# A change to a kernel

A Trainium2 kernel in Tile. Each change is traced through the code before it is run; then its result is given, and at the end why.

## The inputs

From the reference program:

~~~python
D_MODEL = 1024
BATCH = 1
SEQ = 512
DEPTH = 1
MEM_LEN = 256
HEAD_DIM = 64
MIX_WIDTH = D_MODEL
DA_WIDTH = MIX_WIDTH // 2
SB_WIDTH = MIX_WIDTH - DA_WIDTH
DA_HEADS = DA_WIDTH // (2 * HEAD_DIM)
DA_V = 2 * HEAD_DIM
SB_HEADS = SB_WIDTH // HEAD_DIM
DA_Q_COLS = DA_HEADS * 2 * HEAD_DIM
DA_K_COLS = DA_HEADS * 2 * HEAD_DIM
DA_V_COLS = DA_HEADS * DA_V
SB_COLS = SB_HEADS * HEAD_DIM
IN_COLS = DA_Q_COLS + DA_K_COLS + DA_V_COLS + 3 * SB_COLS
ROT_DIM = HEAD_DIM // 4
ROPE_THETA = 500000.0
X_HEADS = 4
X_HEAD_DIM = D_MODEL // X_HEADS
D_FF = 4 * D_MODEL
Q_BLOCK = 128
EPS = 1e-6
kernel_name = "hybrid_diffattn_stickbreaking_block"
_drawn_inputs = setup_inputs
def setup_inputs(seed: int = 0) -> dict:
    key = jax.random.key(seed)
    ks = jax.random.split(key, 24)
    f32 = jnp.float32
    def w(k, shape, fan_in):
        return jax.random.normal(k, shape, f32) * (fan_in ** -0.5)
    def gain(k, shape):
        return 1.0 + 0.02 * jax.random.normal(k, shape, f32)
    L = DEPTH
    return {
        "x": jax.random.normal(ks[0], (BATCH, SEQ, D_MODEL), f32),
        "mem": jax.random.normal(ks[1], (BATCH, MEM_LEN, D_MODEL), f32),
        "positions": jnp.broadcast_to(jnp.arange(SEQ, dtype=jnp.int32), (BATCH, SEQ)),
        "g_mix": gain(ks[2], (L, D_MODEL)),
        "w_in": w(ks[3], (L, D_MODEL, IN_COLS), D_MODEL),
        "lambda_q1": 0.1 * jax.random.normal(ks[4], (L, HEAD_DIM), f32),
        "lambda_k1": 0.1 * jax.random.normal(ks[5], (L, HEAD_DIM), f32),
        "lambda_q2": 0.1 * jax.random.normal(ks[6], (L, HEAD_DIM), f32),
        "lambda_k2": 0.1 * jax.random.normal(ks[7], (L, HEAD_DIM), f32),
        "g_subln": gain(ks[8], (L, DA_V)),
        "w_out": w(ks[9], (L, MIX_WIDTH, D_MODEL), MIX_WIDTH),
        "g_cross": gain(ks[10], (L, D_MODEL)),
        "g_mem": gain(ks[11], (L, D_MODEL)),
        "w_xq": w(ks[12], (L, D_MODEL, D_MODEL), D_MODEL),
        "w_xkv": w(ks[13], (L, D_MODEL, 2 * D_MODEL), D_MODEL),
        "w_xo": w(ks[14], (L, D_MODEL, D_MODEL), D_MODEL),
        "g_mlp": gain(ks[15], (L, D_MODEL)),
        "w_up": w(ks[16], (L, D_MODEL, D_FF), D_MODEL),
        "w_down": w(ks[17], (L, D_FF, D_MODEL), D_FF),
        "g_final": gain(ks[18], (D_MODEL,)),
    }
def setup_inputs(seed=0):
    import zlib
    import numpy as np
    out = dict(_drawn_inputs(seed))
    spreads = {}
    factors = {'g_mix': 2.69,
     'lambda_k1': 3.531,
     'lambda_q2': 3.749,
     'g_subln': 5.441,
     'g_cross': 8.0,
     'g_mem': 8.0,
     'g_mlp': 10.093,
     'g_final': 8.541}
    for name, (base, spread) in spreads.items():
        noise = np.random.default_rng([zlib.crc32(name.encode()), seed]).standard_normal(out[name].shape)
        drawn = base * np.exp(spread * noise) if base else spread * noise
        out[name] = __import__('jax').numpy.asarray(drawn.astype(out[name].dtype))
    for name, factor in factors.items():
        out[name] = (out[name] * factor).astype(out[name].dtype)
    return out
~~~

## The kernel

This version passes the check below. Parts that the changes do not touch are left out, as marked.

~~~python
import math
from contextlib import ExitStack
import concourse.bass as bass
import concourse.tile as tile
from concourse import mybir
from concourse.masks import make_identity
from concourse._compat import with_exitstack
F32 = mybir.dt.float32
F32R = mybir.dt.float32r
BF16 = mybir.dt.bfloat16
I32 = mybir.dt.int32
AF = mybir.ActivationFunctionType
ALU = mybir.AluOpType
AX = mybir.AxisListType
P = 128
S = 512
D = 1024
M = 256
NEG = -1e30
EPS = 1e-6
LAM_INIT = 0.8 - 0.6 * math.exp(-0.3 * 0)
TWO_PI = 6.2831853071795864769252867665590057683943
FREQ = [1.0, 0.1939227432012558, 0.03760603070259094, 0.007292664609849453,
        0.0014142135623842478, 0.00027424818836152554, 5.3182957344688475e-05,
        1.0313385246263351e-05]
def two_pi_parts(bits, n):
    from decimal import Decimal, getcontext
    getcontext().prec = 60
    rest = Decimal("6.28318530717958647692528676655900576839433879875021164194988918")
    parts = []
    for _ in range(n):
        e = math.frexp(float(rest))[1]
        unit = Decimal(2) ** (e - bits)
        q = (rest / unit).to_integral_value(rounding="ROUND_DOWN") * unit
        parts.append(float(q))
        rest -= q
    return parts
@with_exitstack
def tile_decoder_layer(
    ctx: ExitStack,
    tc: tile.TileContext,
    x: bass.AP,
    mem: bass.AP,
    positions: bass.AP,
    g_mix: bass.AP,
    w_in: bass.AP,
    lambda_q1: bass.AP,
    lambda_k1: bass.AP,
    lambda_q2: bass.AP,
    lambda_k2: bass.AP,
    g_subln: bass.AP,
    w_out: bass.AP,
    g_cross: bass.AP,
    g_mem: bass.AP,
    w_xq: bass.AP,
    w_xkv: bass.AP,
    w_xo: bass.AP,
    g_mlp: bass.AP,
    w_up: bass.AP,
    w_down: bass.AP,
    g_final: bass.AP,
    out: bass.AP,
):
    nc = tc.nc
    x, mem, out = x[0], mem[0], out[0]
    w_in, w_out, w_xq, w_xkv, w_xo, w_up, w_down = (
        w[0].rearrange("(c p) n -> p c n", p=P)
        for w in (w_in, w_out, w_xq, w_xkv, w_xo, w_up, w_down)
    )
    cp = ctx.enter_context(tc.tile_pool(name="cp", bufs=1))
    wp = ctx.enter_context(tc.tile_pool(name="wp", bufs=3))
    psum = ExitStack()
    pp = psum.enter_context(tc.tile_pool(name="pp", bufs=1, space=bass.MemoryType.PSUM))
    def mm3(o, l, r, first, last):
        nc.tensor.matmul(o, l[0], r[0], start=first, stop=False)
        nc.tensor.matmul(o, l[0], r[1], start=False, stop=False)
        nc.tensor.matmul(o, l[1], r[0], start=False, stop=last)
    def split(hi, lo, src, scale=1.0, eng=None):
        if isinstance(scale, float):
            nc.scalar.activation(hi, src, AF.Copy, bias=0.0, scale=scale)
        else:
            nc.scalar.activation(hi, src, AF.Identity, bias=0.0, scale=scale)
        if isinstance(scale, float) and scale == 1.0:
            (eng or nc.vector).tensor_tensor(lo, src, hi.bitcast(F32), ALU.subtract)
        else:
            nc.vector.scalar_tensor_tensor(lo, src, scale, hi.bitcast(F32), ALU.mult, ALU.subtract)
    stream, loaded, taken = [], [], [0]
    def want(w, c0, n, k0, kn, dst=None):
        stream.append((w[:, k0:k0 + kn, c0:c0 + n], [P, kn, n], dst))
    def fetch(n):
        while len(loaded) < min(len(stream), n):
            src, shape, dst = stream[len(loaded)]
            raw = wp.tile(shape, F32, tag="raw", name="raw")
            nc.sync.dma_start(raw, src)
            if dst is None:
                dst = [wp.tile(shape, F32R, tag=n, name=n) for n in ("hi", "lo")]
            split(dst[0], dst[1], raw)
            loaded.append(dst)
    def take(ahead=2):
        fetch(taken[0] + 1 + ahead)
        taken[0] += 1
        return loaded[taken[0] - 1]
    def proj_n(act, o, n, last=8, ahead=2):
        whi, wlo = take(ahead)
        for c in range(8):
            if c == last:
                yield None
            mm3(o, (whi[:, c, :], wlo[:, c, :]), (act[0][:, c, :n], act[1][:, c, :n]), c == 0, c == 7)
            yield 1.3e-3 * n
    def run(g):
        for _ in g:
            pass
    def rsqrt(pool, v, n, name, eng=None):
        y = pool.tile([P, n], F32, tag=name, name=name)
        t = pool.tile([P, n], F32, tag=name + "_t", name=name + "_t")
        eng = eng or nc.vector
        eng.tensor_scalar(y.bitcast(I32), v.bitcast(I32), -0.5, float(0x5F3759DF), ALU.mult, ALU.add)
        for _ in range(3):
            eng.tensor_tensor(t, y, y, ALU.mult)
            if eng is nc.vector:
                eng.scalar_tensor_tensor(t, t, -0.5, v, ALU.mult, ALU.mult)
                eng.scalar_tensor_tensor(y, t, 1.5, y, ALU.add, ALU.mult)
            else:
                eng.tensor_tensor(t, t, v, ALU.mult)
                eng.tensor_scalar(t, t, -0.5, 1.5, ALU.mult, ALU.add)
                eng.tensor_tensor(y, t, y, ALU.mult)
        return y
    def mm_tile():
        return pp.tile([P, S], F32, tag="mm", bufs=2, name="mm")
    def sc_tile():
        return pp.tile([P, 2, S], F32, tag="sc", bufs=1, name="sc")
    def tr_tile():
        return pp.tile([P, S], F32, tag="tr", bufs=2, name="tr")
    def av_tile():
        return pp.tile([P, S], F32, tag="av", bufs=2, name="av")
    def want_v(c0):
        for k in range(2):
            want(w_in, c0, 256, 4 * k, 4)
    def want_k_da(h):
        want(w_in, 512 + P * h, P, 0, 8)
    def want_qk_sb(g):
        for j in range(2):
            want(w_in, 1536 + 512 * j + P * g, P, 0, 8)
# ... lines 144 to 159 left out
    for n in range(8):
        want(w_xkv, n * P, P, 0, 8)
    def want_xv(hf):
        for k in range(4):
            want(w_xkv, D + hf * 512, 512, 2 * k, 2)
    def want_n(w, n0, n1):
        for n in range(n0, n1):
            want(w, n * P, P, 0, 8)
    def want_down(q, hf, dst=None):
        for k in range(4):
            want(w_down, hf * 512, 512, 8 * q + 2 * k, 2,
                 None if dst is None else [d[:, 2 * k:2 * k + 2, :] for d in dst])
    want_n(w_xq, 0, 6)
    want_xv(0)
    want_n(w_xq, 6, 8)
    want_xv(1)
    want_n(w_xo, 0, 8)
    want_n(w_up, 0, 8)
    ident = cp.tile([P, P], F32, name="ident")
    make_identity(nc, ident)
    identb = cp.tile([P, P], BF16, name="identb")
    make_identity(nc, identb)
    ones = cp.tile([P, P], F32, name="ones")
    nc.vector.memset(ones, 1.0)
    zero = cp.tile([P, 1], F32, name="zero")
    nc.vector.memset(zero, 0.0)
    masks = []
    for i in range(2):
        m = cp.tile([P, P], BF16, name=f"mask{i}")
        nc.gpsimd.memset(m, 0.0)
        nc.gpsimd.affine_select(m, m, pattern=[[-1, P]], compare_op=ALU.is_ge, fill=NEG,
                                base=-i, channel_multiplier=1)
        masks.append(m)
    gcol = cp.tile([P, 33], F32, name="gcol")
    warm = cp.tile([P, 1], F32, name="warm")
    nc.scalar.activation(warm, zero, AF.Copy, bias=0.0, scale=1.0)
    A = [cp.tile([P, 8, S], F32R, name=f"a{i}") for i in range(2)]
    R = cp.tile([P, 8, S], F32, name="resid")
    for q in range(4):
        if q < 3:
            want_n(w_up, 8 * (q + 1), 8 * (q + 2))
        want_down(q, 0)
        want_down(q, 1, None if q < 3 else A)
    att = ExitStack()
    rs = cp.tile([P, 4], F32, name="rs")
    rs8 = cp.tile([P, 4], F32, name="rs8")
    nrs8 = cp.tile([P, 4], F32, name="nrs8")
    neglam = cp.tile([P, 1], F32, name="neglam")
    qp = att.enter_context(tc.tile_pool(name="qp", bufs=2))
    tabs = [qp.tile([P, S], F32, name=n, bufs=1) for n in ("cosb", "sinb", "rsb")]
    def q_tiles():
        return [qp.tile([P, S], F32R, tag=f"q{h}", bufs=4, name=f"q{h}") for h in range(2)]
    def k_tiles():
        return [qp.tile([P, S], F32R, tag=f"k{h}", bufs=3, name=f"k{h}") for h in range(3)]
    own = [slice(0, 64), slice(64, 128)]
    def put_q(q, src, scale=1.0):
        for h in range(2):
            split(q[h][own[h], :], q[h][own[1 - h], :], src[own[h], :], scale)
    def put_k(k, src):
        for h in range(2):
            split(k[h][own[h], :], k[2][own[h], :], src[own[h], :])
        for h in range(2):
            nc.scalar.copy(k[h][own[1 - h], :], src[own[h], :])
    shuffle = list(range(8, 16)) + list(range(8)) + list(range(16, 32))
    def rope(ps):
        sh = qp.tile([P, S], F32, tag="sh", name="sh")
        nc.vector.stream_shuffle(sh, ps, shuffle)
        t = qp.tile([P, S], F32, tag="rt", name="rt")
        nc.vector.tensor_tensor(t, ps, tabs[0], ALU.mult)
        nc.gpsimd.tensor_tensor(sh, sh, tabs[1], ALU.mult)
        nc.vector.tensor_tensor(t, t, sh, ALU.add)
        return t
    def k_da(k):
        ps = mm_tile()
        yield from proj_n(A, ps, S)
        put_k(k, rope(ps))
    def qk_sb(q, k):
        ps = mm_tile()
        yield from proj_n(A, ps, S)
        put_q(q, ps)
        ps = mm_tile()
        yield from proj_n(A, ps, S)
        t = qp.tile([P, S], F32, tag="rt", name="rt")
        nc.vector.tensor_tensor(t, ps, tabs[2], ALU.mult)
        put_k(k, t)
    def v_proj(put):
        wt = [take(1), take(1)]
        for t2 in range(2):
            ps = mm_tile().rearrange("p (t n) -> p t n", t=2)
            for tt in range(2):
                t = 2 * t2 + tt
                tok = slice(t * P, (t + 1) * P)
                for c in range(8):
                    hi, lo = wt[c // 4]
                    mm3(ps[:, tt, :], (A[0][:, c, tok], A[1][:, c, tok]),
                        (hi[:, c % 4, :], lo[:, c % 4, :]), c == 0, c == 7)
                    yield 0.33
            for tt in range(2):
                put(2 * t2 + tt, ps[:, tt, :])
    def va_proj(v):
        yield from v_proj(lambda t, ps: split(v[:, 0, t, :], v[:, 1, t, :], ps, rs[:, t:t + 1]))
    def vb_proj(v):
        yield from v_proj(lambda t, ps: split(
            v[:, t, :, 0:64], v[:, t, :, 64:128], ps.rearrange("p (h d) -> p h d", h=4), rs[:, t:t + 1]))
    def va_tile():
        return qp.tile([P, 2, 4, 256], F32R, tag="v", bufs=3, name="va")
    def vb_tile():
        return qp.tile([P, 4, 4, P], F32R, tag="v", bufs=3, name="vb")
    class Filler:
        def __init__(self):
            self.items, self.due, self.unit = [], 0.0, 0
        def add(self, not_before, gen):
            self.items.append((not_before, gen))
        def run(self, us):
            self.due += us
            while self.due > 0 and self.items and self.items[0][0] <= self.unit:
                cost = next(self.items[0][1], None)
                if cost is None:
                    self.items.pop(0)
                else:
                    self.due -= cost
            self.due = min(self.due, 0.0)
        def drain(self):
            while self.items:
                self.run(1.0)
    class Mixer:
        def __init__(self, u, qk, v):
            self.u, self.qk, self.v, self.da = u, qk, v, u < 4
            self.w, self.es = [], {}
        def scores(self, i):
# ... lines 290 to 299 left out
            e = at.tile([P, 2, S], F32, tag="e", name="e")
            self.e = e
            if self.da:
                nmax = at.tile([P, 2], F32, tag="nmax", name="nmax")
                nc.vector.tensor_reduce(nmax, sc[:, :, :n], AX.X, ALU.max, negate=True)
                es = at.tile([P, 2], F32, tag="es", name="es")
# ... lines 306 to 313 left out
            else:
                for h in range(2):
                    om = at.tile([P, S], F32, tag="om", name="om")
# ... lines 317 to 322 left out
        def transpose(self, i):
            if not self.w:
                for _ in range(1 if self.da else 2):
                    w = [at.tile([P, 13, P], F32R, tag=f"wt{j}", name=f"wt{j}") for j in range(2)]
                    for a in w:
                        nc.gpsimd.memset(a[:, 11, :].bitcast(F32), 0.0)
                    self.w.append(w)
            for h, w in enumerate(self.w):
                tr = tr_tile().rearrange("p (j q) -> p j q", j=4)
                for j in range(i + 1):
                    nc.tensor.transpose(tr[:, j, :], self.es[i][:, h, j * P:(j + 1) * P], ident)
                blocks = slice(i, 4 * i + 1, 3)
                split(w[0][:, blocks, :], w[1][:, blocks, :], tr[:, :i + 1, :])
        def step(self, i):
            self.scores(i)
            self.es[i] = self.e
        def apply(self):
            if self.da:
# ... lines 341 to 347 left out
                self.sq = at.tile([P, S], F32, tag="sq", bufs=1, name="sq")
# ... lines 349 to 351 left out
            for h in range(2):
# ... lines 353 to 359 left out
                half = qp.tile([64, S], F32, tag="sh", name="half")
                nc.scalar.copy(half, o[64:128, :])
                nc.vector.tensor_tensor(R[h * 64:(h + 1) * 64, 4 + g, :], o[0:64, :], half, ALU.add)
        def norm1(self):
            if not self.da:
                return
            tr = tr_tile().rearrange("p (t n) -> p t n", t=4)
            for t in range(4):
                nc.tensor.matmul(tr[:, t, :], self.sq[:, t * P:(t + 1) * P], ones, start=True, stop=True)
            ms = at.tile([P, 4], F32, tag="ms", name="ms")
            nc.vector.tensor_scalar(ms, tr[:, :, 0], 1.0 / P, EPS, ALU.mult, ALU.add)
            ro = rsqrt(at, ms, 4, "rso", eng=nc.gpsimd)
            self.rb = at.tile([P, 4, P], F32, tag="rb", bufs=1, name="rb")
            nc.vector.tensor_copy(self.rb, ro.unsqueeze(2).broadcast_to([P, 4, P]))
        def norm2(self):
            if not self.da:
                return
            tr = tr_tile()
            for t in range(4):
                nc.tensor.transpose(tr[:, t * P:(t + 1) * P], self.rb[:, t, :], ident)
            rbt = at.tile([P, S], F32, tag="sq", bufs=1, name="rbt")
            nc.scalar.copy(rbt, tr)
            nc.vector.scalar_tensor_tensor(R[:, self.u, :], self.o, gcol[:, 32:33], rbt, ALU.mult, ALU.mult)
    def by_key(w, j):
        b0 = 11 if j == 3 else 4 * j
        n = 2 if j == 3 else 4 - j
        return w[:, b0:b0 + n, :].rearrange("p b q -> p (b q)"), slice(S - n * P, S)
    def put_out(n, ps):
        tr = tr_tile()
        for t in range(4):
            nc.tensor.transpose(tr[:, t * P:(t + 1) * P], xr[n // 2][:, t, (n % 2) * P:(n % 2 + 1) * P], ident)
        nc.scalar.copy(R[:, n, :], tr)
        nc.vector.tensor_tensor(R[:, n, :], ps, R[:, n, :], ALU.add)
        split(B[0][:, n, :], B[1][:, n, :], R[:, n, :], gcol[:, 8 + n:9 + n])
        sq = ssacc if n == 0 else xp.tile([P, S], F32, tag="sqx", bufs=2, name="sqx")
        nc.scalar.activation(sq, R[:, n, :], AF.Square, bias=0.0, scale=1.0)
        if n:
            nc.vector.tensor_tensor(ssacc, ssacc, sq, ALU.add)
    def out_first(n):
        outs[n] = (mm_tile(), None)
        g = proj_n(A, outs[n][0], S, last=7, ahead=2 - n)
        outs[n] = (outs[n][0], g)
        for c, cost in enumerate(g):
            if cost is None:
                return
            assert c < 6 or ready
            yield cost
    PE = mybir.EngineType.PE
    ACT, DVE = mybir.EngineType.Activation, mybir.EngineType.DVE
    order = ExitStack()
    order.enter_context(tc.manual_schedule(engines={PE, ACT, DVE}))
    outs, ready = {}, []
    st = ExitStack()
    sp = st.enter_context(tc.tile_pool(name="st", bufs=1))
    xt = [sp.tile([P, 4, 256], F32, name=f"x{c}") for c in range(4)]
    gm = sp.tile([8, P], F32, name="gm")
    nc.scalar.dma_start(gm, g_mix[0].rearrange("(c p) -> c p", p=P))
    grow = sp.tile([25, P], F32, name="grow")
# ... lines 418 to 420 left out
    def load_x(c):
        nc.sync.dma_start(xt[c], x[:, c * 256:(c + 1) * 256].rearrange("(t p) d -> p t d", p=P))
    pos_i = sp.tile([P, 4], I32, name="pos_i")
    nc.gpsimd.dma_start(pos_i, positions[0].rearrange("(t p) -> p t", p=P))
    lv = sp.tile([P, 4, 64], F32, name="lv")
# ... lines 426 to 431 left out
    ss4 = sp.tile([P, 4, 4], F32, name="ss4")
    def first_chunk(c):
        ps = mm_tile() if c % 2 else tr_tile()
        for t in range(4):
            nc.tensor.transpose(ps[:, t * P:(t + 1) * P], xt[c // 2][:, t, (c % 2) * P:(c % 2 + 1) * P], ident)
        split(A[0][:, c, :], A[1][:, c, :], ps, gcol[:, c:c + 1])
    def first_mm(w, c):
        for h in range(4):
            col = slice(h * P, (h + 1) * P)
            mm3(q_ps[h], (w[0][:, c % 2, col], w[1][:, c % 2, col]), (A[0][:, c, :], A[1][:, c, :]), c == 0, c == 7)
    def squares(c):
        junk = sp.tile([P, 4, 256], F32, tag="junk", bufs=2, name="junk")
        nc.scalar.activation(junk, xt[c], AF.Square, bias=0.0, scale=1.0)
        nc.vector.tensor_reduce(ss4[:, c, :], junk, AX.X, ALU.add)
    wps = mm_tile()
    for _ in range(34):
        nc.tensor.matmul(wps[:, :P], identb, identb, start=True, stop=True)
    load_x(0)
    tr = tr_tile()
# ... lines 451 to 474 left out
    ss = sp.tile([P, 4], F32, name="ss")
# ... lines 476 to 484 left out
    freq = sp.tile([P, 8], F32, name="freq")
    for i, f in enumerate(FREQ):
        nc.gpsimd.memset(freq[:, i:i + 1], f)
    pos = sp.tile([P, 4], F32, name="pos")
    nc.gpsimd.tensor_copy(pos, pos_i)
    ang = sp.tile([P, 4, 8], F32, name="ang")
    nc.gpsimd.tensor_tensor(ang, pos.unsqueeze(2).broadcast_to([P, 4, 8]),
                            freq.unsqueeze(1).broadcast_to([P, 4, 8]), ALU.mult)
    kk = sp.tile([P, 4, 8], F32, name="kk")
    kp = sp.tile([P, 4, 8], F32, name="kp")
# ... lines 495 to 501 left out
    anc = sp.tile([P, 4, 8], F32, name="anc")
# ... lines 503 to 506 left out
    sn = sp.tile([P, 4, 8], F32, name="sn")
    cs = sp.tile([P, 4, 8], F32, name="cs")
    nc.scalar.activation(sn, ang, AF.Sin, bias=0.0, scale=1.0)
    nc.scalar.activation(cs, anc, AF.Sin, bias=0.0, scale=1.0)
# ... lines 511 to 513 left out
    ctok = sp.tile([P, 4, P], F32, name="ctok")
    stok = sp.tile([P, 4, P], F32, name="stok")
    rtok = sp.tile([P, 4, P], F32, name="rtok")
# ... lines 517 to 519 left out
    for half in (0, 64):
# ... lines 521 to 525 left out
    ps = mm_tile()
    g = proj_n(A, ps, S)
    for _ in range(3):
        next(g)
    for src, dst in zip((ctok, stok, rtok), tabs):
        tr = tr_tile()
# ... lines 532 to 538 left out
    lp = sp.tile([P, 2, 64], F32, name="lp")
    nc.vector.tensor_tensor(lp, lv[:, 0:4:2, :], lv[:, 1:4:2, :], ALU.mult)
    ls = sp.tile([P, 2], F32, name="ls")
    nc.vector.tensor_reduce(ls, lp, AX.X, ALU.add)
    nc.scalar.activation(ls, ls, AF.Exp, bias=0.0, scale=1.0)
# ... lines 544 to 546 left out
    at = att.enter_context(tc.tile_pool(name="at", bufs=2, reuse_waits="tile"))
    excl = [at.tile([P, S + 1], F32, name=f"excl{i}", bufs=1) for i in range(2)]
# ... lines 549 to 551 left out
    order.enter_context(tc.manual_schedule(engines={PE}))
    def add_qk(u):
        def gen():
            ks[u] = k_tiles()
            if u < 4:
                yield from k_da(ks[u])
            else:
                qs[u] = q_tiles()
                yield from qk_sb(qs[u], ks[u])
        fill.add(max(0, u - 2), gen())
    def add_v(vs, g, tile_of, proj):
        def gen():
            vs[g] = tile_of()
            yield from proj(vs[g])
        fill.add(0, gen())
    add_qk(1)
    add_v(va, 0, va_tile, va_proj)
# ... lines 569 to 576 left out
    add_v(vb, 1, vb_tile, vb_proj)
    fill.run(10.4)
    budget = [12.2, 12.2, 12.4, 13.4, 13.4, 13.4, 13.4, 4.5]
    prev = None
    for u in range(8):
        if u == 7:
            fill.drain()
            for c in range(6):
                split(A[0][:, c, :], A[1][:, c, :], R[:, c, :], eng=nc.gpsimd)
            fill.add(7, out_first(0))
            fill.add(7, out_first(1))
        fill.unit = u
        m = Mixer(u, (qs[u], ks[u]), None)
        blocks = [0, 1, 2, 3] if u < 7 else [3, 2, 1, 0]
        for n, i in enumerate(blocks):
            m.step(i)
            if u == 0 and 1 <= n < 3:
                put_q(qs[n + 1], rope(q_ps[n + 1]), 0.125)
            if n == 2 and prev:
                prev.norm1()
            fill.run(budget[u] / 8)
            if n == 0 and prev:
                prev.transpose(3)
            if n == 1 and prev:
                prev.v = (va if prev.da else vb)[prev.u // 2 % 2]
                prev.apply()
            if n:
                m.transpose(blocks[n - 1])
            if n == 1 and u == 7:
                split(A[0][:, 6, :], A[1][:, 6, :], R[:, 6, :])
                ready.append(6)
            fill.run(budget[u] / 8)
            if n == 3 and prev:
                prev.norm2()
        prev = m
    fill.run(1.0)
    prev.transpose(0)
    fill.run(0.7)
    prev.v = vb[1]
    prev.apply()
    split(A[0][:, 7, :], A[1][:, 7, :], R[:, 7, :])
    fill.drain()
    att.close()
    order.close()
    ctx.enter_context(tc.manual_schedule(engines={PE, ACT, DVE}))
    bp = ctx.enter_context(tc.tile_pool(name="bp", bufs=1, reuse_waits="tile"))
    B = [bp.tile([P, 8, S], F32R, name=f"b{i}") for i in range(2)]
    rx = bp.tile([P, 4], F32, name="rx")
    nrx = bp.tile([P, 4], F32, name="nrx")
    cross = ExitStack()
    xp = cross.enter_context(tc.tile_pool(name="xp", bufs=1, reuse_waits="tile"))
    ssacc = xp.tile([P, S], F32, name="ssacc")
    xr = {}
    mg = [xp.tile([P, 8, M], F32R, name=f"mg{i}") for i in range(2)]
    mt = [xp.tile([P, D], F32, tag="ex", bufs=2, name="mt") for _ in range(2)]
    for m in range(2):
        nc.sync.dma_start(mt[m], mem[m * P:(m + 1) * P, :])
    sm = xp.tile([P, 2], F32, name="sm")
    def mem_norm():
        for m in range(2):
            junk = xp.tile([P, D], F32, tag="pt0", bufs=2, name="junkm")
            nc.scalar.activation(junk, mt[m], AF.Square, bias=0.0, scale=1.0, accum_out=sm[:, m:m + 1])
        nc.gpsimd.tensor_scalar(sm, sm, 1.0 / D, EPS, ALU.mult, ALU.add)
        rm = rsqrt(xp, sm, 2, "rsm", eng=nc.gpsimd)
        for m in range(2):
            nc.gpsimd.tensor_scalar(mt[m], mt[m], rm[:, m:m + 1], None, ALU.mult)
    def mem_transpose(c):
        tr = tr_tile().rearrange("p (c m) -> p c m", c=2)
        for cc in range(2):
            for m in range(2):
                nc.tensor.transpose(tr[:, cc, m * P:(m + 1) * P], mt[m][:, (c + cc) * P:(c + cc + 1) * P], ident)
        for cc in range(2):
            split(mg[0][:, c + cc, :], mg[1][:, c + cc, :], tr[:, cc, :], gcol[:, 16 + c + cc:17 + c + cc])
    for n in range(8):
        if n % 2 == 0:
            xr[n // 2] = xp.tile([P, 4, 256], F32, tag="xr", bufs=2, name="xr")
            nc.sync.dma_start(xr[n // 2], x[:, n * P:(n + 2) * P].rearrange("(t p) d -> p t d", p=P))
        if n < 2:
            ps, g = outs[n]
            run(g)
        else:
            ps = mm_tile()
            run(proj_n(A, ps, S))
        put_out(n, ps)
        if n == 1:
# ... lines 662 to 664 left out
    kx = [xp.tile([P, 8, M], F32R, name=f"kx{i}") for i in range(2)]
    vx = [xp.tile([P, 2, D], F32R, name=f"vx{i}") for i in range(2)]
    for n in range(8):
        ps = mm_tile()
        run(proj_n(mg, ps[:, :M], M))
        split(kx[0][:, n, :], kx[1][:, n, :], ps[:, :M])
        if n == 1:
            tr = tr_tile().rearrange("p (t n) -> p t n", t=4)
            for t in range(4):
                nc.tensor.matmul(tr[:, t, :], ssacc[:, t * P:(t + 1) * P], ones, start=True, stop=True)
            ms = xp.tile([P, 4], F32, name="msx")
            nc.vector.tensor_scalar(ms, tr[:, :, 0], 1.0 / D, EPS, ALU.mult, ALU.add)
            r = rsqrt(xp, ms, 4, "rsh", eng=nc.gpsimd)
            nc.gpsimd.tensor_scalar(rx, r, 1.0 / 16, None, ALU.mult)
            nc.gpsimd.tensor_scalar(nrx, r, -1.0 / 16, None, ALU.mult)
    def xq(n):
        ps = mm_tile()
        run(proj_n(B, ps, S))
        split(A[0][:, n, :], A[1][:, n, :], ps)
    pv = {}
    def xv(hf, k):
        if k == 0:
            pv[hf] = [mm_tile(), mm_tile()]
        hi, lo = take()
        for m in range(2):
            tok = slice(m * P, (m + 1) * P)
            for c in range(2):
                mm3(pv[hf][m], (mg[0][:, 2 * k + c, tok], mg[1][:, 2 * k + c, tok]),
                    (hi[:, c, :], lo[:, c, :]), k == 0 and c == 0, k == 3 and c == 1)
        if k == 3:
            for m in range(2):
                cols = slice(hf * 512, (hf + 1) * 512)
                split(vx[0][:, m, cols], vx[1][:, m, cols], pv[hf][m])
    xe, pts = {}, {}
    def xscores(h):
        sc = sc_tile().rearrange("p b (t m) -> p (b t) m", t=2)
# ... lines 701 to 706 left out
        bias = xp.tile([P, 4], F32, tag="bias", bufs=2, name="bias")
        nc.vector.tensor_reduce(bias, sc, AX.X, ALU.max)
        nc.vector.tensor_tensor(bias, bias, nrx, ALU.mult)
        e = xp.tile([P, 4, M], F32, tag="ex", bufs=2, name="ex")
        es = xp.tile([P, 4], F32, tag="esx", bufs=2, name="esx")
        for t in range(4):
            nc.scalar.activation(e[:, t, :], sc[:, t, :], AF.Exp, bias=bias[:, t:t + 1],
                                 scale=rx[:, t:t + 1], accum_out=es[:, t:t + 1])
        xe[h] = e, es
    def xnorm(h):
        e, es = xe[h]
        nc.vector.reciprocal(es, es)
        nc.vector.tensor_tensor(e, e, es.unsqueeze(2).broadcast_to([P, 4, M]), ALU.mult)
    def xtranspose(h):
        pt = pts[h] = [xp.tile([P, 2, S], F32R, tag=f"pt{i}", bufs=2, name=f"pt{i}") for i in range(2)]
        for m in range(2):
            tr = tr_tile()
            for t in range(4):
                nc.tensor.transpose(tr[:, t * P:(t + 1) * P], xe[h][0][:, t, m * P:(m + 1) * P], ident)
            split(pt[0][:, m, :], pt[1][:, m, :], tr)
    def xapply(h):
        pt = pts[h]
        for c in range(2):
            ch = 2 * h + c
            o = av_tile()
            for m in range(2):
                mm3(o, (vx[0][:, m, ch * P:(ch + 1) * P], vx[1][:, m, ch * P:(ch + 1) * P]),
                    (pt[0][:, m, :], pt[1][:, m, :]), m == 0, m == 1)
            split(B[0][:, ch, :], B[1][:, ch, :], o)
    for n in range(4):
        xq(n)
# ... lines 738 to 763 left out
    xnorm(3)
    xv(1, 2)
    xtranspose(3)
    xv(1, 3)
    xapply(2)
    xapply(3)
    for n in range(8):
        ps = mm_tile()
        outs[n] = (ps, proj_n(B, ps, S, last=6, ahead=1 if n == 1 else 2))
        if n == 1:
            for k in range(2):
                for cost in outs[k][1]:
                    if cost is None:
                        break
        if n >= 1:
            for k in ((0, 1) if n == 1 else (n,)):
                ps, g = outs[k]
                run(g)
                nc.vector.tensor_tensor(R[:, k, :], ps, R[:, k, :], ALU.add)
                split(A[0][:, k, :], A[1][:, k, :], R[:, k, :], gcol[:, 24 + k:25 + k])
    cross.close()
    psum.close()
    pq = ctx.enter_context(tc.tile_pool(name="pq", bufs=1, space=bass.MemoryType.PSUM, reuse_waits="tile"))
    ml = ctx.enter_context(tc.tile_pool(name="ml", bufs=1, reuse_waits="tile"))
    C = [ml.tile([P, 8, S], F32R, name=f"c{i}") for i in range(2)]
    acc = ml.tile([P, 4, D], F32, name="acc")
    gf = ml.tile([P, D], F32, name="gf")
    nc.sync.dma_start(gf, g_final.unsqueeze(0).broadcast_to([P, D]))
    r2 = ml.tile([P, 4], F32, name="r2")
    def up_tile():
        return pq.tile([P, S], F32, tag="up", bufs=2, name="up")
    def put_up(f, dst, ps):
        t = ml.tile([P, S], F32, tag="relu", bufs=2, name="relu")
        nc.scalar.activation(t, ps, AF.Relu, bias=0.0, scale=1.0)
        nc.vector.tensor_tensor(t, t, t, ALU.mult)
        split(dst[0][:, f, :], dst[1][:, f, :], t)
    def up(f, dst):
        ps = up_tile()
        run(proj_n(A, ps, S))
        put_up(f, dst, ps)
    def dn_tile():
        return pq.tile([P, S], F32, tag="dn", bufs=6, name="dn")
    def add_down(t, hf, ps):
        a = acc[:, t, hf * 512:(hf + 1) * 512]
        nc.vector.scalar_tensor_tensor(a, ps, r2[:, t:t + 1], a, ALU.mult, ALU.add)
    def down(hf, src):
        ps = [dn_tile() for _ in range(4)]
        for k in range(4):
            hi, lo = take()
            for t in range(4):
                tok = slice(t * P, (t + 1) * P)
                for c in range(2):
                    f = 2 * k + c
                    mm3(ps[t], (src[0][:, f, tok], src[1][:, f, tok]), (hi[:, c, :], lo[:, c, :]),
                        f == 0, f == 7)
        for t in range(4):
            add_down(t, hf, ps[t])
    ups = [up_tile() for _ in range(2)]
    gens = [proj_n(A, ps, S, last=7, ahead=2 - f) for f, ps in enumerate(ups)]
    for g in gens:
        for cost in g:
            if cost is None:
                break
    for f in range(2):
        run(gens[f])
        put_up(f, B, ups[f])
    ss = ml.tile([P, 4], F32, name="ssh")
    for f in range(2, 8):
        if 2 <= f < 6:
            t = f - 2
            for hf in range(2):
                tr = dn_tile()
                for c in range(4):
                    nc.tensor.transpose(tr[:, c * P:(c + 1) * P], R[:, 4 * hf + c, t * P:(t + 1) * P], ident)
                nc.scalar.copy(acc[:, t, hf * 512:(hf + 1) * 512], tr)
            junk = ml.tile([P, D], F32, tag="junk", name="junkh")
            nc.scalar.activation(junk, acc[:, t, :], AF.Square, bias=0.0, scale=1.0, accum_out=ss[:, t:t + 1])
        up(f, B)
    nc.gpsimd.tensor_scalar(ss, ss, 1.0 / D, EPS, ALU.mult, ALU.add)
    r = rsqrt(ml, ss, 4, "rsm2", eng=nc.gpsimd)
    nc.gpsimd.tensor_tensor(r2, r, r, ALU.mult)
    bufs = [B, C]
    for q in range(4):
        if q < 3:
            for f in range(8):
                up(f, bufs[(q + 1) % 2])
        down(0, bufs[q % 2])
        if q < 3:
            down(1, bufs[q % 2])
    src = bufs[1]
    for k in range(4):
        take()
    for t in range(4):
        tok = slice(t * P, (t + 1) * P)
        ps = dn_tile()
        for f in range(8):
            mm3(ps, (src[0][:, f, tok], src[1][:, f, tok]), (A[0][:, f, :], A[1][:, f, :]), f == 0, f == 7)
        add_down(t, 1, ps)
        fs = ml.tile([P, 1], F32, tag="fs", bufs=2, name="fs")
        junk = ml.tile([P, D], F32, tag="junk", name="junko")
        nc.scalar.activation(junk, acc[:, t, :], AF.Square, bias=0.0, scale=1.0, accum_out=fs)
        nc.vector.tensor_scalar(fs, fs, 1.0 / D, EPS, ALU.mult, ALU.add)
        r = rsqrt(ml, fs, 1, "rsf")
        o = ml.tile([P, D], F32, tag="o", bufs=2, name="o")
        nc.vector.scalar_tensor_tensor(o, acc[:, t, :], r, gf, ALU.mult, ALU.mult)
        nc.sync.dma_start(out[tok, :], o)
_INS = ["x", "mem", "positions", "g_mix", "w_in", "lambda_q1", "lambda_k1", "lambda_q2", "lambda_k2",
        "g_subln", "w_out", "g_cross", "g_mem", "w_xq", "w_xkv", "w_xo", "g_mlp", "w_up", "w_down",
        "g_final"]
_OUTS = [((1, 512, 1024), "float32")]
def kernel(**inputs):
    import numpy as _np
    import concourse.bacc as _bacc
    import concourse.tile as _tile
    from concourse import mybir as _mybir
    from concourse.bass_utils import run_bass_kernel_spmd as _run
    nc = _bacc.Bacc("TRN2", target_bir_lowering=False, num_devices=1)
    arrays, args = {}, []
    for name in _INS:
        a = _np.ascontiguousarray(inputs[name])
        arrays[f"in_{name}_dram"] = a
        args.append(nc.dram_tensor(f"in_{name}_dram", a.shape, _mybir.dt.from_np(a.dtype), kind="ExternalInput").ap())
    for i, (shape, dtype) in enumerate(_OUTS):
        dt = _mybir.dt.from_np(_np.dtype(dtype))
        args.append(nc.dram_tensor(f"out_{i}_dram", shape, dt, kind="ExternalOutput").ap())
    with _tile.TileContext(nc) as tc:
        tile_decoder_layer(tc, *args)
    r = _run(nc, [arrays], core_ids=[0])
    got = tuple(r.results[0][f"out_{i}_dram"] for i in range(len(_OUTS)))
    return got[0]
~~~

## The check

Each version is built for the chip and then run in the instruction-level simulator with its race detector on. The run must end, and the outputs must be finite and agree with the reference within bounds. A version can fail by a data race, a semaphore race, a deadlock, NaN or inf, wrong values, a read of memory that it has not written, or a refusal by the build. The simulator fills memory that was never written with NaN and refuses most reads of bytes that still belong to an earlier tile. Tile gives a tile its slot at its first write; tiles of one tag take their slots in the order in which the code first writes them, while other ready work may be reordered; a deadlock over slots is found when the kernel is built.

## Change 1, to the kernel above

~~~diff
--- before.py
+++ after.py
@@ -1,3 +1,4 @@
+import itertools
 import math
 from contextlib import ExitStack
 import concourse.bass as bass
@@ -17,6 +18,7 @@
 D = 1024
 M = 256
 NEG = -1e30
+DOWN = (0, 2, 1, 3)
 EPS = 1e-6
 LAM_INIT = 0.8 - 0.6 * math.exp(-0.3 * 0)
 TWO_PI = 6.2831853071795864769252867665590057683943
@@ -69,8 +71,7 @@
     )
     cp = ctx.enter_context(tc.tile_pool(name="cp", bufs=1))
     wp = ctx.enter_context(tc.tile_pool(name="wp", bufs=3))
-    psum = ExitStack()
-    pp = psum.enter_context(tc.tile_pool(name="pp", bufs=1, space=bass.MemoryType.PSUM))
+    pp = ctx.enter_context(tc.tile_pool(name="pp", bufs=1, space=bass.MemoryType.PSUM))
     def mm3(o, l, r, first, last):
         nc.tensor.matmul(o, l[0], r[0], start=first, stop=False)
         nc.tensor.matmul(o, l[0], r[1], start=False, stop=False)
@@ -85,17 +86,20 @@
         else:
             nc.vector.scalar_tensor_tensor(lo, src, scale, hi.bitcast(F32), ALU.mult, ALU.subtract)
     stream, loaded, taken = [], [], [0]
+    def load(src, pool=wp, tag="raw", **kw):
+        raw = pool.tile(src.shape, F32, tag=tag, name=tag, **kw)
+        nc.sync.dma_start(raw, src)
+        return raw
+    def parts(raw, dst=None):
+        if dst is None:
+            dst = [wp.tile(raw.shape, F32R, tag=n, name=n) for n in ("hi", "lo")]
+        split(dst[0], dst[1], raw)
+        return dst
     def want(w, c0, n, k0, kn, dst=None):
-        stream.append((w[:, k0:k0 + kn, c0:c0 + n], [P, kn, n], dst))
+        stream.append(lambda: parts(load(w[:, k0:k0 + kn, c0:c0 + n]), dst))
     def fetch(n):
         while len(loaded) < min(len(stream), n):
-            src, shape, dst = stream[len(loaded)]
-            raw = wp.tile(shape, F32, tag="raw", name="raw")
-            nc.sync.dma_start(raw, src)
-            if dst is None:
-                dst = [wp.tile(shape, F32R, tag=n, name=n) for n in ("hi", "lo")]
-            split(dst[0], dst[1], raw)
-            loaded.append(dst)
+            loaded.append(stream[len(loaded)]())
     def take(ahead=2):
         fetch(taken[0] + 1 + ahead)
         taken[0] += 1
@@ -166,7 +170,7 @@
         for n in range(n0, n1):
             want(w, n * P, P, 0, 8)
     def want_down(q, hf, dst=None):
-        for k in range(4):
+        for k in DOWN:
             want(w_down, hf * 512, 512, 8 * q + 2 * k, 2,
                  None if dst is None else [d[:, 2 * k:2 * k + 2, :] for d in dst])
     want_n(w_xq, 0, 6)
@@ -174,7 +178,6 @@
     want_n(w_xq, 6, 8)
     want_xv(1)
     want_n(w_xo, 0, 8)
-    want_n(w_up, 0, 8)
     ident = cp.tile([P, P], F32, name="ident")
     make_identity(nc, ident)
     identb = cp.tile([P, P], BF16, name="identb")
@@ -195,11 +198,6 @@
     nc.scalar.activation(warm, zero, AF.Copy, bias=0.0, scale=1.0)
     A = [cp.tile([P, 8, S], F32R, name=f"a{i}") for i in range(2)]
     R = cp.tile([P, 8, S], F32, name="resid")
-    for q in range(4):
-        if q < 3:
-            want_n(w_up, 8 * (q + 1), 8 * (q + 2))
-        want_down(q, 0)
-        want_down(q, 1, None if q < 3 else A)
     att = ExitStack()
     rs = cp.tile([P, 4], F32, name="rs")
     rs8 = cp.tile([P, 4], F32, name="rs8")
@@ -767,6 +765,93 @@
     xv(1, 3)
     xapply(2)
     xapply(3)
+    cross.close()
+    ml = ctx.enter_context(tc.tile_pool(name="ml", bufs=1, reuse_waits="tile"))
+    H = [[b[:, 0:4, :] for b in B], [b[:, 4:8, :] for b in B],
+         [ml.tile([P, 4, S], F32R, name=f"h{i}") for i in range(2)]]
+    T = [[ml.tile([P, 4, 256], F32R, name=f"t{j}{i}") for i in range(2)] for j in range(3)]
+    acc = ml.tile([P, 4, D], F32, name="acc")
+    gf = ml.tile([P, D], F32, name="gf")
+    nc.sync.dma_start(gf, g_final.unsqueeze(0).broadcast_to([P, D]))
+    r2 = ml.tile([P, 4], F32, name="r2")
+    ss = ml.tile([P, 4], F32, name="ssh")
+    def up_items(q, g):
+        blk = {}
+        c0 = q * 1024 + g * 256
+        def block(i, j, **kw):
+            c = c0 + 512 * i
+            return load(w_up[:, 4 * j:4 * j + 4, c:c + 256], **kw)
+        def p1():
+            blk[11] = block(0, 0, pool=ml, tag="blk", bufs=4)
+            return parts(blk[11])
+        def p5():
+            blk[21] = block(1, 0, pool=ml, tag="blk", bufs=4)
+            blk[22] = block(1, 1)
+            blk["s"] = wp.tile([P, 4, 256], F32, tag="raw", name="s")
+            nc.vector.tensor_tensor(blk["s"], blk[21], blk[22], ALU.add)
+            return parts(blk["s"])
+        def p2():
+            blk[12] = block(0, 1)
+            return parts(blk[12])
+        def p6():
+            nc.vector.tensor_tensor(blk["s"], blk["s"], blk[11], ALU.subtract)
+            return parts(blk["s"])
+        def p3():
+            nc.vector.tensor_tensor(blk[12], blk[12], blk["s"], ALU.subtract)
+            return parts(blk[12])
+        def p4():
+            return parts(blk[22])
+        def p7():
+            nc.vector.tensor_tensor(blk[11], blk[11], blk[21], ALU.subtract)
+            return parts(blk[11])
+        return [p1, p5, p2, p6, p3, p4, p7]
+    def weave(a, b):
+        return [x for pair in itertools.zip_longest(a, b) for x in pair if x is not None]
+    def up_steps(u):
+        return [("U", u, i) for i in range(7)]
+    def down_steps(q):
+        return [("D", q, i) for i in range(8)]
+    steps = up_steps(0) + up_steps(1)
+    for q in range(3):
+        steps += weave(up_steps(2 * q + 2), down_steps(q)) + up_steps(2 * q + 3)
+    steps += down_steps(3)
+    items = {}
+    for kind, n, i in steps:
+        if kind == "U":
+            if i == 0:
+                items[n] = up_items(n // 2, n % 2)
+            stream.append(items[n][i])
+        elif i % 4 == 0:
+            k = len(stream)
+            want_down(n, i // 4, A if (n, i) == (3, 4) else None)
+            items["D"] = stream[k:]
+            del stream[k + 1:]
+        else:
+            stream.append(items["D"][i % 4])
+    G = [h.bitcast(F32) for h in H[2]]
+    lower, upper = slice(0, 256), slice(256, 512)
+    def put_xo(n, ps):
+        nc.vector.tensor_tensor(R[:, n, :], ps, R[:, n, :], ALU.add)
+        g = G[n // 4][:, n % 4, :]
+        nc.scalar.activation(g, R[:, n, :], AF.Copy, bias=0.0, scale=gcol[:, 24 + n:25 + n])
+        if n < 4:
+            split(A[0][:, n, lower], A[1][:, n, lower], g[:, lower])
+            nc.vector.tensor_tensor(g[:, lower], g[:, upper], g[:, lower], ALU.subtract)
+            split(A[0][:, n, upper], A[1][:, n, upper], g[:, lower])
+            return
+        split(A[0][:, n, :], A[1][:, n, :], g)
+        c = n - 4
+        first = G[0][:, c, :]
+        nc.vector.tensor_tensor(first[:, lower], g[:, upper], first[:, lower], ALU.subtract)
+        split(T[0][0][:, c, :], T[0][1][:, c, :], first[:, lower])
+        nc.vector.tensor_tensor(first[:, upper], g[:, upper], first[:, upper], ALU.subtract)
+        split(T[1][0][:, c, :], T[1][1][:, c, :], first[:, upper])
+        nc.vector.tensor_tensor(g[:, lower], first[:, lower], g[:, lower], ALU.subtract)
+        split(T[2][0][:, c, :], T[2][1][:, c, :], g[:, lower])
+    def residual(t, hf, ps):
+        for c in range(4):
+            nc.tensor.transpose(ps[:, c * P:(c + 1) * P], R[:, 4 * hf + c, t * P:(t + 1) * P], ident)
+        nc.scalar.copy(acc[:, t, hf * 512:(hf + 1) * 512], ps)
     for n in range(8):
         ps = mm_tile()
         outs[n] = (ps, proj_n(B, ps, S, last=6, ahead=1 if n == 1 else 2))
@@ -779,92 +864,110 @@
             for k in ((0, 1) if n == 1 else (n,)):
                 ps, g = outs[k]
                 run(g)
-                nc.vector.tensor_tensor(R[:, k, :], ps, R[:, k, :], ALU.add)
-                split(A[0][:, k, :], A[1][:, k, :], R[:, k, :], gcol[:, 24 + k:25 + k])
-    cross.close()
-    psum.close()
-    pq = ctx.enter_context(tc.tile_pool(name="pq", bufs=1, space=bass.MemoryType.PSUM, reuse_waits="tile"))
-    ml = ctx.enter_context(tc.tile_pool(name="ml", bufs=1, reuse_waits="tile"))
-    C = [ml.tile([P, 8, S], F32R, name=f"c{i}") for i in range(2)]
-    acc = ml.tile([P, 4, D], F32, name="acc")
-    gf = ml.tile([P, D], F32, name="gf")
-    nc.sync.dma_start(gf, g_final.unsqueeze(0).broadcast_to([P, D]))
-    r2 = ml.tile([P, 4], F32, name="r2")
-    def up_tile():
-        return pq.tile([P, S], F32, tag="up", bufs=2, name="up")
-    def put_up(f, dst, ps):
-        t = ml.tile([P, S], F32, tag="relu", bufs=2, name="relu")
-        nc.scalar.activation(t, ps, AF.Relu, bias=0.0, scale=1.0)
-        nc.vector.tensor_tensor(t, t, t, ALU.mult)
-        split(dst[0][:, f, :], dst[1][:, f, :], t)
-    def up(f, dst):
-        ps = up_tile()
-        run(proj_n(A, ps, S))
-        put_up(f, dst, ps)
-    def dn_tile():
-        return pq.tile([P, S], F32, tag="dn", bufs=6, name="dn")
+                put_xo(k, ps)
+        if n >= 4:
+            residual(n - 4, 0, tr_tile())
+    half = [slice(0, 4), slice(4, 8)]
+    b11, t1 = ([a[:, half[0], s] for a in A] for s in (lower, upper))
+    b21, b22 = ([a[:, half[1], s] for a in A] for s in (lower, upper))
+    t2, t3, t4 = T
+    banks = [tr_tile(), tr_tile(), av_tile(), av_tile()]
+    def product(b):
+        bank = banks[0]
+        banks.append(banks.pop(0))
+        whi, wlo = take()
+        for i in range(2):
+            for c in range(4):
+                mm3(bank[:, i * 256:(i + 1) * 256], (whi[:, c, i * P:(i + 1) * P], wlo[:, c, i * P:(i + 1) * P]),
+                    (b[0][:, c, :], b[1][:, c, :]), c == 0, c == 3)
+        return bank
+    def up_group(u):
+        p1, p5, u2, u4 = (R[:, i, :] for i in range(4))
+        add = nc.vector.tensor_tensor
+        def put(i, j, c):
+            nc.scalar.activation(c, c, AF.Relu, bias=0.0, scale=1.0)
+            nc.scalar.activation(c, c, AF.Square, bias=0.0, scale=1.0)
+            hi, lo = (d[:, 2 * i:2 * i + 2, j * 256:(j + 1) * 256] for d in H[u % 3])
+            split(hi, lo, c.rearrange("p (f t) -> p f t", f=2))
+        c11, c12, c21, c22 = (R[:, 4 + i, :] for i in range(4))
+        nc.scalar.copy(p1, product(b11))
+        yield
+        nc.scalar.copy(p5, product(t1))
+        yield
+        add(c11, product(b21), p1, ALU.add)
+        put(0, 0, c11)
+        yield
+        add(u2, product(t2), p1, ALU.add)
+        add(u4, u2, p5, ALU.add)
+        yield
+        add(c12, product(b22), u4, ALU.add)
+        put(0, 1, c12)
+        yield
+        m4 = product(t4)
+        yield
+        add(u2, product(t3), u2, ALU.add)
+        add(c21, u2, m4, ALU.subtract)
+        add(c22, u2, p5, ALU.add)
+        put(1, 0, c21)
+        put(1, 1, c22)
+        yield
+    def act(q, f):
+        h = H[(2 * q + f % 4 // 2) % 3]
+        return [a[:, 2 * (f // 4) + f % 2, :] for a in h]
+    def dn_tiles():
+        sc = sc_tile()
+        return [mm_tile(), mm_tile(), sc[:, 0, :], sc[:, 1, :]]
     def add_down(t, hf, ps):
         a = acc[:, t, hf * 512:(hf + 1) * 512]
         nc.vector.scalar_tensor_tensor(a, ps, r2[:, t:t + 1], a, ALU.mult, ALU.add)
-    def down(hf, src):
-        ps = [dn_tile() for _ in range(4)]
-        for k in range(4):
+    def down(q, hf, ps):
+        for n, k in enumerate(DOWN):
             hi, lo = take()
             for t in range(4):
                 tok = slice(t * P, (t + 1) * P)
                 for c in range(2):
-                    f = 2 * k + c
-                    mm3(ps[t], (src[0][:, f, tok], src[1][:, f, tok]), (hi[:, c, :], lo[:, c, :]),
-                        f == 0, f == 7)
+                    ahi, alo = act(q, 2 * k + c)
+                    mm3(ps[t], (ahi[:, tok], alo[:, tok]), (hi[:, c, :], lo[:, c, :]),
+                        n == 0 and c == 0, n == 3 and c == 1)
+            if n == 3:
+                for t in range(4):
+                    add_down(t, hf, ps[t])
+            yield
+    def up_norm():
         for t in range(4):
-            add_down(t, hf, ps[t])
-    ups = [up_tile() for _ in range(2)]
-    gens = [proj_n(A, ps, S, last=7, ahead=2 - f) for f, ps in enumerate(ups)]
-    for g in gens:
-        for cost in g:
-            if cost is None:
-                break
-    for f in range(2):
-        run(gens[f])
-        put_up(f, B, ups[f])
-    ss = ml.tile([P, 4], F32, name="ssh")
-    for f in range(2, 8):
-        if 2 <= f < 6:
-            t = f - 2
-            for hf in range(2):
-                tr = dn_tile()
-                for c in range(4):
-                    nc.tensor.transpose(tr[:, c * P:(c + 1) * P], R[:, 4 * hf + c, t * P:(t + 1) * P], ident)
-                nc.scalar.copy(acc[:, t, hf * 512:(hf + 1) * 512], tr)
             junk = ml.tile([P, D], F32, tag="junk", name="junkh")
             nc.scalar.activation(junk, acc[:, t, :], AF.Square, bias=0.0, scale=1.0, accum_out=ss[:, t:t + 1])
-        up(f, B)
-    nc.gpsimd.tensor_scalar(ss, ss, 1.0 / D, EPS, ALU.mult, ALU.add)
-    r = rsqrt(ml, ss, 4, "rsm2", eng=nc.gpsimd)
-    nc.gpsimd.tensor_tensor(r2, r, r, ALU.mult)
-    bufs = [B, C]
-    for q in range(4):
-        if q < 3:
-            for f in range(8):
-                up(f, bufs[(q + 1) % 2])
-        down(0, bufs[q % 2])
-        if q < 3:
-            down(1, bufs[q % 2])
-    src = bufs[1]
+        nc.gpsimd.tensor_scalar(ss, ss, 1.0 / D, EPS, ALU.mult, ALU.add)
+        r = rsqrt(ml, ss, 4, "rsm2", eng=nc.gpsimd)
+        nc.gpsimd.tensor_tensor(r2, r, r, ALU.mult)
+    at_work = {}
+    for kind, n, i in steps[:-4]:
+        if kind == "U":
+            if i == 0:
+                at_work["U"] = up_group(n)
+        elif i % 4 == 0:
+            at_work["D"] = down(n, i // 4, dn_tiles() if n < 3 else list(banks))
+        next(at_work[kind])
+        if (kind, n, i) == ("U", 0, 1):
+            for t in range(4):
+                residual(t, 1, mm_tile())
+        if (kind, n, i) == ("U", 0, 6):
+            up_norm()
     for k in range(4):
         take()
+    dn = dn_tiles()
     for t in range(4):
         tok = slice(t * P, (t + 1) * P)
-        ps = dn_tile()
         for f in range(8):
-            mm3(ps, (src[0][:, f, tok], src[1][:, f, tok]), (A[0][:, f, :], A[1][:, f, :]), f == 0, f == 7)
-        add_down(t, 1, ps)
+            hi, lo = act(3, f)
+            mm3(dn[t], (hi[:, tok], lo[:, tok]), (A[0][:, f, :], A[1][:, f, :]), f == 0, f == 7)
+        add_down(t, 1, dn[t])
         fs = ml.tile([P, 1], F32, tag="fs", bufs=2, name="fs")
         junk = ml.tile([P, D], F32, tag="junk", name="junko")
         nc.scalar.activation(junk, acc[:, t, :], AF.Square, bias=0.0, scale=1.0, accum_out=fs)
         nc.vector.tensor_scalar(fs, fs, 1.0 / D, EPS, ALU.mult, ALU.add)
         r = rsqrt(ml, fs, 1, "rsf")
-        o = ml.tile([P, D], F32, tag="o", bufs=2, name="o")
+        o = R[:, 2 * t:2 * t + 2, :].rearrange("p c n -> p (c n)")
         nc.vector.scalar_tensor_tensor(o, acc[:, t, :], r, gf, ALU.mult, ALU.mult)
         nc.sync.dma_start(out[tok, :], o)
 _INS = ["x", "mem", "positions", "g_mix", "w_in", "lambda_q1", "lambda_k1", "lambda_q2", "lambda_k2",
~~~

### Trace

**1. The diff in order.**
- `DOWN = (0, 2, 1, 3)` orders the down-projection slices.
- `psum.close()` and pool `pq` go; `pp` (tags mm 2, sc 1 of two banks, tr 2, av 2) stays open.
- `stream` becomes a list of closures. `load` makes a `raw` tile and a DMA, and `parts` makes `hi`/`lo`.
- The w_up and w_down requests move to after `cross.close()`.
- Pool `ml` is new in content: `h0/h1`, six `t` tiles, `acc`, `gf`, and tag `blk` with 4 bufs.
- `up_items` builds seven weight operands per group. `weave` mixes them with down loads.
- `put_xo` makes the activation operands. `residual` fills `acc`.
- `product`/`up_group` form seven products per group on four banks, with scratch in `R`.
- `down` becomes a generator, and the output goes through slices of `R`.

**2. Algebra.** Let Aij be weight block (column half i, contraction half j), and Bjk the activations.
- The weight items are A11, S1=A21+A22, A12, S2=S1-A11, S4=A12-S2, A22, and S3=A11-A21.
- For n<4, `g[:, lower]` becomes B12-B11 = T1, and `upper` keeps B12.
- For n>=4, `first[:, lower]` = B22-T1 = T2, `first[:, upper]` = B22-B12 = T3, and `g[:, lower]` = T2-B21 = T4.
- `product` is called with b11, t1, b21, t2, b22, t4, t3, which pairs with p1, p5, p2, p6, p3, p4, p7.
- The outputs are c11=P1+P2, u2=P1+P6, u4=u2+P5, c12=u4+P3, c21=u2+P7-P4, and c22=u2+P7+P5.

These are the seven-product identities, and the values agree.

**3. Column mapping.** Group g, half i covers columns 256g+512i, so f = 2g+4i+{0,1}. `act` picks H[(2q + f%4//2)%3] and index 2*(f//4)+f%2, the same place `put` writes. With `DOWN`, k=0 and 2 use f=0,1,4,5 (group 0), and k=1 and 3 use group 1. The destination slices for `A` carry k itself, so permuting the order does not misplace them.

**4. Is R overwritten too early?** `residual(n - 4, 0, ...)` reads R[0..3] before `up_group` begins. `residual(t, 1, ...)` runs after step ("U",0,1), when only R[0] and R[1] have been rewritten. R[4] (c11) is first written at step 2. The scratch is therefore safe in program order, and Tile adds the cross-engine waits.

**5. PSUM.** `banks` holds both tr and both av tiles. `residual(t, 1, mm_tile())` uses mm. `dn_tiles` uses mm, mm and the two sc banks. This makes eight banks. In `product`, the two halves i=0,1 of a bank run one after the other. The second `start` clears bits over the bank, but the first half's group is already complete, and the Trainium skill's PSUM page says that only bits are cleared, not data. The sums stay intact.

**6. SBUF.** Per partition in KiB, large tiles only:
- cp: A 32, R 16, and about 2 for constants.
- wp: 3 tags x 3 x 4 = 36.
- B: 32.
- ml: h 16, t 24, acc 16, gf 4, blk 16, junk 4 = 80.

The total is about 198 plus small tiles, below the roughly 208 usable.

**7. Operand question in `put_xo`.** `AF.Copy` is given `scale=gcol[...]`, while `split` chooses `AF.Identity` for such a scale. The activation formula admits a per-partition scale. The Trainium skill does not say that Copy refuses one, so this remains an open, smaller doubt.

**8. Raw slots, group without weaving.** Tag `raw` has bufs=3 and every tile is 4 KiB. By item:
- p1: no raw tile (`blk`).
- p5: `blk[21]` in `blk`, `blk[22]` raw, `blk["s"]` raw. Two are live.
- p2: `blk[12] = block(0, 1)` raw. Three are live.
- p6: rewrites and splits `s`. Three are live.
- p3: reads `s`, and rewrites and splits `blk[12]`. Both are released after it.
- p4: last read of `blk[22]`. Now none is live.

Groups 0 and 1 run in this form, and the next p5 finds free slots. The unwoven part closes exactly at the limit of three.

**9. Raw slots, woven group.** `steps += weave(up_steps(2 * q + 2), down_steps(q))`. For q=0, `zip_longest` gives U0 D0 U1 D1 U2 D2 U3 D3 U4 and so on. Each D item is `parts(load(...))` with one `raw` tile.
- U0 (p1): 0 held. D0: 1 used, then released after its split.
- U1 (p5): `blk[22]` and `s` hold 2. D1: takes the third, then releases it.
- U2 (p2): `blk[12]` takes the third. 3 are held.
- D2: its `dma_start(raw, src)` is a first write needing a fourth slot.

Could one of the three be free by then? `s` is still read by `nc.vector.tensor_tensor(blk[12], blk[12], blk["s"], ALU.subtract)` in p3 (U4). `blk[12]` is split there too, and `blk[22]` is split in p4 (U5). All three releases lie behind D2 in the code.

**10. Can p6, p3 or p4 overtake D2?** `fetch` emits strictly in stream order. D2's split puts an activation on ACT and a subtract on VectorE, both reading the D2 raw tile. `tc.manual_schedule(engines={PE, ACT, DVE})` is open here, so these engines keep code order. p3's vector subtract and its ACT split come after D2's. The cycle is as follows: D2's DMA waits for a raw slot; the slot waits for p3 or p4; those wait on ACT and VectorE behind D2's split; and that split waits for D2's DMA. Fetching two ahead only moves emission relative to the matmuls. It does not change this order.

**11. Do other tags relieve it?** `blk` has four buffers, holds `blk[11]` and `blk[21]` of each group, and is not short. `hi`/`lo` are consumed by earlier products. Neither supplies a raw slot. D3 would meet the same shortage.

**12. Remaining places.** H[2] is used as `G` before group 2 writes it. Group 2q+3 overwrites H[2q%3] after `down(q)` has finished. The output slices of `R` at 2t, 2t+1 are written after all up groups. No earlier fault appears.

**13. Weighing.** The arithmetic, banks and space hold. The slot cycle at the third down load of the first woven group follows from the printed lines on every schedule. It should be found when the kernel is built, as a deadlock over tag `raw`. The Copy scale is the only rival, as a refusal.

Verdict before the run: it deadlocks (chance of passing: 6 in 100).

### Result

The version deadlocked.

~~~text
DeadlockException: Deadlock detected!
Tile blk_5661 (needed by I-5662, InstDMACopy from kernel.py::91) is waiting for a slot of tag 'blk' (without tag= or offset=, a tile's tag is its name) of pool 'ml' (bufs=4); all of that tag's slots are held by blk_4939, blk_5010, blk_5434, blk_5464.
Tile raw_5109 (needed by I-5110, InstDMACopy from kernel.py::91) is waiting for a slot of tag 'raw' (without tag= or offset=, a tile's tag is its name) of pool 'wp' (bufs=3); all of that tag's slots are held by raw_5012, raw_5078, s_5014.
If the tiles on a line above must be live at the same time, raise bufs= for their tag or give some of them another tag.
  line 992, in kernel: with _tile.TileContext(nc) as tc:
~~~

## Trying a fix

Step 9 found it: raw_5109 is the third down load, and raw_5012, raw_5078 and s_5014 are `blk[22]`, `blk[12]` and `blk["s"]`. The wait of blk_5661 follows from it. Moving `s` to tag `blk`, where two of four are held, frees one raw slot at no cost in space.

~~~diff
--- before.py
+++ after.py
@@ -788,5 +788,5 @@
             blk[21] = block(1, 0, pool=ml, tag="blk", bufs=4)
             blk[22] = block(1, 1)
-            blk["s"] = wp.tile([P, 4, 256], F32, tag="raw", name="s")
+            blk["s"] = ml.tile([P, 4, 256], F32, tag="blk", bufs=4, name="s")
             nc.vector.tensor_tensor(blk["s"], blk[21], blk[22], ALU.add)
             return parts(blk["s"])
~~~

A woven group then holds at most two raw tiles, and each down load takes and frees the third. Tag `blk` holds three per group; the next p1 takes the fourth, and the next p5 follows the releases in p3 and p7, so every release precedes its need in code order. The SBUF total is unchanged. What remains is a fault that the deadlock hid: `AF.Copy` with a column scale, a reuse race or the looser sums of seven products. Chance of passing: 77 in 100.

The patched version was refused by the build.

~~~text
DOES NOT COMPILE: [INTERNAL_ERROR] [NCC_INLA001] Unhandled exception with message: === BIR verification failed ===
Reason: Instruction output is consumed by FP32r matmult I-5776 but is not rounded to FP32r
Instruction: I-4188
Opcode: Activation
Instruction Source: (Activation: I-4188)Source Kernel "kernel:"File "kernel.py",line 836
Output index: 0
Argument AP:
Access Pattern: [[2048,128],[1,512]]
Offset: 0
Memory Location: {h0_4124}@SB<0,137504>(128x8192)#Internal DebugInfo: <h0_4124||[128, 4, 512]>
[cut]
~~~

### A second try, on top of the first

The deadlock is gone, and a refusal that it hid now shows. The message names Activation I-4188, whose output, 512 elements wide, lies in h0_4124, a 128x4x512 tile, and says that FP32r matmult I-5776 consumes it unrounded. That is the `AF.Copy` of `put_xo`: `G = [h.bitcast(F32) for h in H[2]]` lets it write plain F32 into tiles whose values the down products read as F32R, through `act`. The message is cut after that. The in-place subtracts of `put_xo` make the same slip. A repair can keep the unrounded F32 scratch, 16 KiB as `G` has it, outside any F32R tile. `acc` has that size: `put_xo(n)` ends its use of row n - 4 before `residual(n - 4, 0, ...)` overwrites the first half, and `residual(t, 1, ...)` comes after the loop.

~~~diff
--- before.py
+++ after.py
@@ -829,5 +829,5 @@
         else:
             stream.append(items["D"][i % 4])
-    G = [h.bitcast(F32) for h in H[2]]
+    G = [acc[:, :, 0:512], acc[:, :, 512:1024]]
     lower, upper = slice(0, 256), slice(256, 512)
     def put_xo(n, ps):
~~~

All writes to `h0` and `h1` now come from `split`, as F32R, and `acc` never feeds a matmul. Chunk c of `G[0]` and `G[1]` is the two halves of row c of `acc`; n<4 fills the first, n>=4 the second, and both are spent before the residual copies land. Space stays the same and no new cycle over slots appears. The cut message may have hidden another refusal, and the values have not yet been compared. Chance of passing: 83 in 100.

The patched version passed the check.

The run confirms both cures together: the deadlock and the refusal are gone and the outputs agree. The patched version was not run on a chip. The first patch removes a real cycle over slots. The second meets a rule of the build: in the code order `split` rewrites `h0` and `h1` before any down product reads them, so no product would have read the unrounded values. Both leave the change's steps in place. The first gives up some room to load ahead, since `s` now takes a slot of `blk`. The second makes the `residual` copies wait for the reads of `put_xo` on that row of `acc`. The first forecast's "What remains is" named three risks, and the fault that appeared was none of them.

## Why change 1 failed

Two rules decide the case. The first comes from the code and the deadlock message: tiles that must be live together, plus a load that must pass before they die, must fit in the tag's `bufs`. Before the change `fetch` split each `raw` tile right after its load, so in code order no raw tile stayed live across a later load.

The second comes from the refusal: an instruction that computes values into a tile that an FP32r matmul reads, as this Activation does, must round its output to FP32r. Writing through a plain F32 view does not exempt it, even where `split` rewrites the bytes before the matmul reads them. The view alone is not the fault: `nc.gpsimd.memset(a[:, 11, :].bitcast(F32), 0.0)` writes zeros through one into an F32R tile, and the kernel passes with it. Before the change the F32 values of this stage stayed in F32 tiles such as `R` and `relu`, and `split` alone filled the operands `A`, `B` and `C` of its products.

On a chip. The build stops while the instructions are being ordered, so no program exists and nothing reaches a chip.

The trace in hindsight. The verdict was right, and steps 8 to 10 reached the real cause of the deadlock.

Step 11 is false where it says `blk` "is not short": at the stall all four slots are held by two pairs, and blk_5661 waits. It only follows from the raw cycle, because it went away with it, so the finding stands. The first try's "where two of four are held" likewise counts one group only.

Step 12 looked at `H[2]` used as `G` for its timing and not its dtype, and "No earlier fault appears" passed over the second fault. Step 13's "only rival" is false for the same reason.

Step 7's doubt is settled: the patched version passed with that `AF.Copy` and its column scale. The refusal named the same activation, but for its unrounded output. The space count of 80 KiB for `ml` holds, and neither patch changes it.

To carry over. When a change weaves a second stream of loads between steps that keep tiles of the same tag live, count the held tiles at each interleaved load, and check whether any release lies behind that load in a fixed engine order. When scratch borrows a tile that matmuls read as F32R, check the dtype of every write to it as well as its timing.
